# Two-layer trunk mixing forgetting attention, retention, convolutional feed-forward and gated embeddings

A Trainium2 kernel in Tile, and a series of changes to it. Each change is traced through the code, then its result is given.

Each of two layers multiplies activations by float32r high and low weight halves, accumulating three products per block on TensorE in PSUM tiles `d` and `s`. Generators for the dense projections are woven with generators for four attention pairs (`fox`) and four retention pairs (`ret`), so that the code issues their instructions interleaved. ScalarE and VectorE evacuate PSUM, and with GpSimd they split operands and compute softmax, decay, group norm and gating, while the sync queue moves weights and tiles. SBUF tiles share slots by tag (`mh` 9, `st` 6, `tp` 5, `L` 4, `c` 3, `u` 16). A tile takes its slot at its first write, in code order within its tag, and gives it up after its last reader, which with the tracked data dependences orders the engines.

## The inputs

The reference program's inputs, by name, type and shape:

~~~text
x: float32 [1, 1024, 1024]
p: float32 [2, 1, 1024, 256]
attn_norm_w: float32 [2, 1024]
w_in: float32 [2, 1024, 3592]
forget_bias: float32 [2, 8]
w_out: float32 [2, 1024, 1024]
ffn_norm_w: float32 [2, 1024]
w_up: float32 [2, 1024, 5632]
conv_w: float32 [2, 3, 2816]
conv_b: float32 [2, 2816]
w_down: float32 [2, 2816, 1024]
ple_norm_w: float32 [2, 1024]
w_ple_gate: float32 [2, 1024, 1024]
w_ple_proj: float32 [2, 256, 1024]
final_norm_w: float32 [1024]
~~~

## The kernel

This version passes the check below.

~~~python
from contextlib import ExitStack
import numpy as np
import concourse.bass as bass
import concourse.tile as tile
from concourse import mybir
from concourse._compat import with_exitstack
F32 = mybir.dt.float32
F32R = mybir.dt.float32r
AF = mybir.ActivationFunctionType
ALU = mybir.AluOpType
AX = mybir.AxisListType
PSUM = bass.MemoryType.PSUM
DRAM = bass.MemoryType.DRAM
DEPTH = 2
D = 1024
T = 1024
P = 128
KC = D // P
NB = T // P
HD = 64
NH = 8
DFF = 2816
FC = DFF // P
PLE = 256
EPS = 1e-6
GN_EPS = 1e-5
BIG = 1e30
FVW = 264
DENSE = ("fi1", "fi2", "fv1", "fi3", "rv0", "ri0", "rg0", "ri1", "rv1", "ri2", "rg1", "ri3", "em0")
SPANS = ((6, 42), (42, 83), (83, 122), (132.1, 160), (160, 185), (185, 215), (235.1, 250), (252, 270))
PIECES = ((0,512),(512,512))
NW_ATTN, NW_FFN, NW_PLE, NW_FINAL = 0, 1, 2, 6
@with_exitstack
def trunk(ctx, tc, ap):
    nc = tc.nc
    const = ctx.enter_context(tc.tile_pool(name="const", bufs=1))
    sb = ctx.enter_context(tc.tile_pool(name="sb", bufs=1))
    ps = ctx.enter_context(tc.tile_pool(name="ps", bufs=1, space=PSUM))
    dr = ctx.enter_context(tc.tile_pool(name="dr", bufs=2, space=DRAM))
    BUFS = dict(st=6, tp=5, L=4, c=3, u=16, mh=9)
    def G(tag, name, dt=F32, shape=(P, T)):
        return sb.tile(list(shape), dt, name=name, tag=tag, bufs=BUFS[tag])
    def dpsum():
        return ps.tile([P, T], F32, name="d", tag="d", bufs=2)
    def spsum():
        return ps.tile([P, 512], F32, name="s", tag="s", bufs=4)
    def hb(name, dt=F32):
        return sb.tile([P, 512], dt, name=name, tag="hb", bufs=4)
    def small(name, shape, dt=F32, bufs=2):
        return sb.tile(list(shape), dt, name=name, tag=name, bufs=bufs)
    def cload(name, shape, src):
        t = const.tile(list(shape), F32, name=name)
        nc.sync.dma_start(t, src)
        return t
    def split(dst_hi, dst_lo, src, eng=None):
        nc.scalar.copy(dst_hi, src)
        (eng or nc.vector).tensor_tensor(dst_lo, src, dst_hi.bitcast(F32), op=ALU.subtract)
    def split_scaled(dst_hi, dst_lo, src, scale):
        nc.scalar.activation(dst_hi, src, AF.Copy, scale=scale)
        nc.vector.scalar_tensor_tensor(dst_lo, src, scale, dst_hi.bitcast(F32), op0=ALU.mult, op1=ALU.subtract)
    def load_w(src, kk, width, eng):
        raw = sb.tile([P, kk, width], F32, name="wr", tag="wr", bufs=2)
        nc.sync.dma_start(raw, src)
        hi = sb.tile([P, kk, width], F32R, name="wh", tag="wh", bufs=2)
        lo = sb.tile([P, kk, width], F32R, name="wl", tag="wl", bufs=2)
        split(hi, lo, raw, eng)
        return hi, lo
    def weight_order():
        V, G_ = nc.vector, nc.gpsimd
        for l in range(DEPTH):
            qk = lambda j: (ap["wqk"][l, j], KC, P, G_)
            tm = lambda j: [(ap["wtm"][l, j, i], 4, 256, G_) for i in range(2)]
            fv0 = [(ap["wfv"][l][i], 4, FVW, G_) for i in range(2)]
            specs = {"fi": lambda i: [qk(i), qk(4 + i)], "fv": lambda i: tm(0), "ri": lambda i: [qk(8 + i), qk(12 + i)],
                     "rv": lambda i: tm(1 + i), "rg": lambda i: tm(3 + i),
                     "em": lambda i: [(ap["wproj"][l, j], 8, P, V) for j in range(2)]}
            yield from specs["fi"](0) + fv0
            for d in DENSE:
                yield from specs[d[:2]](int(d[2]))
            yield from [(ap["wout"][l, m], KC, P, V) for m in range(KC)]
            for kind, at in ffn_order:
                if kind == "up":
                    yield from [(ap["wup"][l, at], KC, P, V), (ap["wup"][l, FC + at], KC, P, V)]
                else:
                    rows = ap["wdown"][l, at[0] * P:(at[-1] + 1) * P, :].rearrange("(o p) n -> p o n", p=P)
                    cols = D // len(at)
                    yield from [(rows[:, :, i * cols:(i + 1) * cols], len(at), cols, V) for i in range(len(at))]
            for _ in range(len(PIECES) if l + 1 == DEPTH else 1):
                yield from [(ap["wgate"][l, m], KC, P, G_ if m % 2 else V) for m in range(KC)]
    groups = [[2 * g, 2 * g + 1] for g in range(FC // 2)]
    ffn_order = []
    for j in range(FC):
        ffn_order.append(("up", j))
        late = FC - 1 if j >= FC - 2 else j
        if late % 2 == 0 and j:
            ffn_order.append(("down", groups[j // 2 - 1]))
    ffn_order += [("down", g) for g in groups[-2:]]
    order = weight_order()
    ahead = []
    def fetch():
        for spec in order:
            ahead.append(load_w(*spec))
            return
    def weights():
        fetch()
        return ahead.pop(0)
    def mm_fm(outs, whi, wlo, xhi, xlo, start, stop):
        for x, s in ((xhi, start), (xlo, False)):
            for h in range(2):
                nc.tensor.matmul(outs[h], whi, x[:, h * 512:(h + 1) * 512], start=s, stop=False)
        for h in range(2):
            nc.tensor.matmul(outs[h], wlo, xhi[:, h * 512:(h + 1) * 512], start=False, stop=stop)
    def g_dense_fm(w, x, got, base=0, n=KC):
        d = dpsum()
        outs = [d[:, 0:512], d[:, 512:1024]]
        for k in range(n):
            mm_fm(outs, w[0][:, base + k, :], w[1][:, base + k, :], x[k][0], x[k][1], k == 0, k == n - 1)
            yield 1.3
        got.append(d)
    def dense_fm(w, x):
        got = []
        for _ in g_dense_fm(w, x, got):
            pass
        return got[0]
    def mm_tm(o, x, b, k, hi, lo, start, stop):
        tok = slice(b * P, (b + 1) * P)
        nc.tensor.matmul(o, x[k][0][:, tok], hi, start=start, stop=False)
        nc.tensor.matmul(o, x[k][0][:, tok], lo, start=False, stop=False)
        nc.tensor.matmul(o, x[k][1][:, tok], hi, start=False, stop=stop)
    def g_dense_tm(x, evac):
        ds = [dpsum(), dpsum()]
        for i in range(2):
            hi, lo = weights()
            for b in range(NB):
                o = ds[b // 4][:, (b % 4) * 256:(b % 4 + 1) * 256]
                for k in range(4):
                    mm_tm(o, x, b, 4 * i + k, hi[:, k, :], lo[:, k, :], i == 0 and k == 0 and b % 2 == 0, i == 1 and k == 3 and b % 2 == 1)
                if i == 1 and b % 2 == 1:
                    for bb in (b - 1, b):
                        evac(bb, ds[bb // 4][:, (bb % 4) * 256:(bb % 4 + 1) * 256])
                yield 1.3
    def dense_tm_wide(x, width, evac):
        w0 = weights()
        w1 = weights()
        for b in range(NB):
            if b % 2 == 0:
                d = dpsum()
            o = d[:, (b % 2) * 512:(b % 2) * 512 + width]
            for k in range(KC):
                hi, lo = (w0, w1)[k // 4]
                mm_tm(o, x, b, k, hi[:, k % 4, :], lo[:, k % 4, :], k == 0, k == KC - 1)
            evac(b, o)
    class Stats:
        def __init__(self, width=T):
            self.ssq = None
            self.n = 0
            self.width = width
        def add(self, h, room):
            if self.ssq is None:
                self.ssq = G("c", "ssq", F32, (P, self.width))
            at = 0
            for t in room:
                n = t.shape[-1]
                c = slice(at, at + n)
                at += n
                if self.n == 0:
                    nc.scalar.activation(self.ssq[:, c], h[:, c], AF.Square)
                else:
                    nc.scalar.activation(t, h[:, c], AF.Square)
                    nc.vector.tensor_tensor(self.ssq[:, c], self.ssq[:, c], t, op=ALU.add)
            self.n += 1
        def finish(self, tag="rb"):
            nb = self.width // P
            s = spsum()
            for b in range(nb):
                nc.tensor.matmul(s[:, b:b + 1], self.ssq[:, b * P:(b + 1) * P], ones[:, 0:1], start=True, stop=True)
            rc = small("rc", [P, NB])
            nc.vector.tensor_scalar(rc[:, 0:nb], s[:, 0:nb], 1.0 / D, EPS, op0=ALU.mult, op1=ALU.add)
            nc.gpsimd.tensor_tensor(rc[:, 0:nb], rc[:, 0:nb], mhalf[:, 0:nb], op=ALU.pow)
            rb = sb.tile([P, T], F32, name="rb", tag="rb", bufs=1) if tag == "rb" else hb(tag)
            for at in range(0, nb, 4):
                w = min(4, nb - at)
                s = spsum()
                for j in range(w):
                    nc.tensor.matmul(s[:, j * P:(j + 1) * P], rc[:, at + j:at + j + 1].to_broadcast([P, P]), ident, start=True, stop=True)
                nc.scalar.copy(rb[:, at * P:(at + w) * P], s[:, 0:w * P])
            return rc, rb
    def make_u(h, scale):
        hi, lo = G("u", "uh", F32R), G("u", "ul", F32R)
        split_scaled(hi, lo, h, scale)
        return hi, lo
    nw = cload("nw", [P, 7, KC], ap["nw"])
    fetch()
    x_raw = []
    for k in range(KC):
        if k == 2:
            fetch()
        t = G("mh", "x")
        nc.sync.dma_start(t, ap["xT"][k])
        x_raw.append(t)
    ident = cload("ident", [P, P], ap["ident"])
    upper = cload("upper", [P, P], ap["upper"])
    maskf = hb("maskf")
    nc.sync.dma_start(maskf[:, 0:P], ap["mask"])
    fbias = const.tile([P, DEPTH, NH], F32, name="fbias")
    nc.sync.dma_start(fbias, ap["fbias"].unsqueeze(0).to_broadcast([P, DEPTH, NH]))
    convp = cload("convp", [P, DEPTH, FC, 4], ap["conv"])
    ones = const.tile([P, P], F32, name="ones")
    nc.gpsimd.memset(ones, 1.0)
    mhalf = const.tile([P, 16], F32, name="mhalf")
    nc.gpsimd.memset(mhalf, -0.5)
    def forget_rows(flog):
        n = NB * NH
        room = hb("fr")
        e, den, z, acc, lf2, tot2, cum = (room[:, i * n:(i + 1) * n] for i in range(7))
        x = flog.rearrange("p b h -> p (b h)")
        nc.vector.tensor_scalar(e, x, -1.0, None, op0=ALU.mult)
        nc.vector.tensor_tensor(e, e, x, op=ALU.min)
        nc.scalar.activation(e, e, AF.Exp)
        nc.vector.tensor_scalar(den, e, 2.0, None, op0=ALU.add)
        nc.vector.reciprocal(den, den)
        nc.vector.tensor_tensor(e, e, den, op=ALU.mult)
        nc.vector.tensor_tensor(z, e, e, op=ALU.mult)
        terms = [2.0 / (2 * i + 1) for i in range(9)]
        nc.vector.tensor_scalar(acc, z, terms[8], terms[7], op0=ALU.mult, op1=ALU.add)
        for i in range(6, -1, -1):
            nc.vector.tensor_tensor(acc, acc, z, op=ALU.mult)
            nc.vector.tensor_scalar(acc, acc, terms[i], None, op0=ALU.add)
        nc.vector.tensor_tensor(acc, acc, e, op=ALU.mult)
        nc.vector.scalar_tensor_tensor(lf2.rearrange("p (h b) -> p h b", h=NH), flog.rearrange("p b h -> p h b"), 0.0,
                                       acc.rearrange("p (b h) -> p h b", h=NH), op0=ALU.min, op1=ALU.subtract)
        s = spsum()
        nc.tensor.matmul(s[:, 0:n], upper, lf2, start=True, stop=True)
        nc.tensor.matmul(s[:, 128:128 + n], ones, lf2, start=True, stop=True)
        tot = tot2.rearrange("p (h b) -> p h b", h=NH)
        nc.vector.memset(tot[:, :, 0:1], 0.0)
        t3 = s[:, 128:128 + n].rearrange("p (h b) -> p h b", b=NB)
        for b in range(1, NB):
            nc.vector.tensor_tensor(tot[:, :, b:b + 1], tot[:, :, b - 1:b], t3[:, :, b - 1:b], op=ALU.add)
        nc.vector.tensor_tensor(cum, s[:, 0:n], tot2, op=ALU.add)
        s2 = spsum()
        nc.tensor.transpose(s2[0:n, 0:P], cum, ident)
        rows = small("f_r", [n, P], bufs=1)
        nc.scalar.copy(rows, s2[0:n, 0:P])
        scratch = dr.tile([NH, NB * P], F32, name="cum_rows")
        nc.sync.dma_start(scratch.rearrange("h (b t) -> (h b) t", t=P), rows)
        return scratch
    def stack_pair(qd, kd, rb):
        q = G("tp", "qs")
        nc.vector.scalar_tensor_tensor(q, qd, -(HD ** -0.5), rb, op0=ALU.mult, op1=ALU.mult)
        qh, ql = G("tp", "qh", F32R), G("tp", "ql", F32R)
        split(qh, ql, q, nc.gpsimd)
        k = G("tp", "ks")
        nc.vector.tensor_tensor(k, kd, rb, op=ALU.mult)
        kh, kl = G("tp", "kh", F32R), G("tp", "kl", F32R)
        split(kh, kl, k, nc.gpsimd)
        out = []
        halves = (slice(0, HD), slice(HD, P))
        for h in range(2):
            qq, ka, kb = G("st", "qq", F32R), G("st", "ka", F32R), G("st", "kb", F32R)
            own, oth = halves[h], halves[1 - h]
            for dst, src in ((qq[own], qh[own]), (qq[oth], ql[own]), (ka[own], kh[own]), (ka[oth], kh[own]),
                             (kb[own], kl[own]), (kb[oth], kl[own])):
                nc.sync.dma_start(dst.bitcast(F32), src.bitcast(F32))
            out.append((qq, ka, kb))
        return out
    def fox_scores(L, i, qq, ka, kb, yb):
        n = (i + 1) * P
        mn = small("mn", [P, 2], bufs=6)
        qs = slice(i * P, (i + 1) * P)
        ng = (n + 511) // 512
        for g in range(ng):
            lo, hi = g * 512, min(n, (g + 1) * 512)
            s = spsum()
            w = hi - lo
            last = hi == n
            nc.tensor.matmul(s[:, 0:w], qq[:, qs], ka[:, lo:hi], start=True, stop=False)
            nc.tensor.matmul(s[:, 0:w], qq[:, qs], kb[:, lo:hi], start=False, stop=not last)
            if last:
                nc.tensor.matmul(s[:, w - P:w], identr, maskr, start=False, stop=True)
            nc.vector.tensor_tensor_reduce(
                out=L[:, lo:hi], in0=s[:, 0:w], in1=yb[:, lo:hi], scale=1.0,
                scalar=3e38 if g == 0 else mn[:, 0:1], op0=ALU.add, op1=ALU.min, accum_out=mn[:, g:g + 1])
        sm = small("fsum", [P, 1], bufs=6)
        nc.scalar.activation(L[:, 0:n], L[:, 0:n], AF.Exp, scale=-1.0, bias=mn[:, ng - 1:ng], accum_out=sm)
        nc.vector.reciprocal(sm, sm)
        if i % 2 == 0:
            nc.scalar.activation(L[:, 0:n], L[:, 0:n], AF.Copy, scale=sm)
        else:
            nc.vector.tensor_scalar(L[:, 0:n], L[:, 0:n], sm, None, op0=ALU.mult)
    class FoxStep:
        def __init__(self, h, r, ops, yb, vst, mixed):
            self.h, self.r, self.ops, self.yb, self.vst, self.mixed = h, r, ops, yb, vst, mixed
            self.room = 1 if r < 2 else 2
            self.probs = None
            self.av = None
        def scores(self, q):
            i = 2 * self.r + q
            if q == 0:
                t = [G("L", "L") for _ in range(self.room)]
                if self.room == 1:
                    n = (i + 1) * P
                    self.probs = [t[0][:, 0:n], t[0][:, n:2 * n + P]]
                else:
                    self.probs = t
            fox_scores(self.probs[q], i, *self.ops, self.yb)
            return 0.25 + (i + 1) * 0.108
        def turn(self, kp):
            s = spsum()
            w = 512 if kp < self.r else 384
            for q in range(2):
                for kk in range(2):
                    kb = 2 * kp + kk
                    p = self.probs[q][:, kb * P:(kb + 1) * P] if kb <= 2 * self.r + q else None
                    if kb == 2 * self.r + 1:
                        if q == 1:
                            nc.tensor.transpose(s[:, 256:384], p, ident)
                    else:
                        nc.tensor.transpose(s[:, kk * 256 + q * P:kk * 256 + (q + 1) * P], p, ident)
            hi, lo = hb("pth", F32R), hb("ptl", F32R)
            nc.scalar.copy(hi[:, 0:w], s[:, 0:w])
            nc.vector.tensor_tensor(lo[:, 0:w], s[:, 0:w], hi[:, 0:w].bitcast(F32), op=ALU.subtract)
            return hi, lo
        def values(self, kp, pts):
            if kp == 0:
                self.av = spsum()
            av, vst, r, h = self.av, self.vst, self.r, self.h
            for kk in range(2):
                kb = 2 * kp + kk
                for n, pt in enumerate(pts):
                    if kb == 2 * r + 1:
                        nc.tensor.matmul(av[:, P:256], vst[:, kb, :], pt[:, 256:384], start=False, stop=n == 1)
                    else:
                        nc.tensor.matmul(av[:, 0:256], vst[:, kb, :], pt[:, kk * 256:(kk + 1) * 256],
                                         start=kb == 0 and n == 0, stop=False)
            if kp == r:
                own = slice(h * HD, (h + 1) * HD)
                oth = slice((1 - h) * HD, (2 - h) * HD)
                tmp = small("avt", [P, 256], bufs=1)
                nc.scalar.copy(tmp[own], av[oth, 0:256])
                nc.vector.tensor_tensor(self.mixed[own, r * 256:(r + 1) * 256], av[own, 0:256], tmp[own], op=ALU.add)
    def g_fox_pair(ops, vst, scratch, pair, mixed):
        steps = []
        for h in range(2):
            yb = G("c", "yb")
            nc.sync.dma_start(yb, scratch[2 * pair + h:2 * pair + h + 1, :].to_broadcast([P, T]))
            steps += [FoxStep(h, r, ops[h], yb, vst[h], mixed) for r in range(4)]
        todo = [(st, q) for st in steps for q in range(2)]
        free = BUFS["L"]
        lag = None
        for n, st in enumerate(steps):
            for kp in range(st.r + 1):
                while todo:
                    nx, q = todo[0]
                    ahead_by = steps.index(nx) - n
                    if ahead_by > 2 or (q == 0 and free < nx.room) or (ahead_by > 0 and kp * 2 + 2 < q + ahead_by):
                        break
                    todo.pop(0)
                    free -= nx.room if q == 0 else 0
                    yield nx.scores(q)
                    if ahead_by > 0:
                        break
                pts = st.turn(kp)
                yield 0.46
                if lag is not None:
                    lag[0].values(*lag[1:])
                    yield 0.44
                lag = (st, kp, pts)
            free += st.room
        lag[0].values(*lag[1:])
        yield 0.44
    def rope(d, cs, sn, dec, out):
        sw = G("tp", "sw")
        for a, b in ((0, 32), (32, 0), (64, 96), (96, 64)):
            nc.scalar.copy(sw[a:a + 32, :], d[b:b + 32, :])
        nc.vector.tensor_tensor(out, d, cs, op=ALU.mult)
        nc.vector.tensor_tensor(sw, sw, sn, op=ALU.mult)
        nc.vector.tensor_tensor(out, out, sw, op=ALU.add)
        o3 = out.rearrange("p (c i) -> p c i", i=P)
        nc.vector.tensor_tensor(o3, o3, dec.unsqueeze(1).to_broadcast([P, NB, P]), op=ALU.mult)
    def g_retention(dec, qn, kn, v, rg, mixed, tail):
        kz = [G("L", "kz0"), G("L", "kz1")]
        for h in range(2):
            r0, z0 = h * HD, (1 - h) * HD
            nc.gpsimd.memset(kz[h][z0:z0 + HD, :], 0.0)
            nc.scalar.copy(kz[h][r0:r0 + HD, :], kn[r0:r0 + HD, :])
        kt = G("tp", "kt")
        for g in range(2):
            s = spsum()
            for j in range(4):
                c = 4 * g + j
                nc.tensor.transpose(s[:, j * P:(j + 1) * P], kn[:, c * P:(c + 1) * P], ident)
            nc.scalar.copy(kt[:, g * 512:(g + 1) * 512], s)
            yield 0.46
        state = [None]
        sms = []
        y = None
        lag = 2
        def chunk(c):
            cs = slice(c * P, (c + 1) * P)
            sc = spsum()
            for h in range(2):
                nc.tensor.matmul(sc[:, h * P:(h + 1) * P], kz[h][:, cs], qn[:, cs], start=True, stop=True)
            if c < NB - 1:
                nc.tensor.matmul(sc[:, 256:384], kt[:, cs], v[:, c, :], start=True, stop=True)
                new = small("state", [P, P], bufs=4)
                if state[-1] is None:
                    nc.vector.tensor_tensor(new, sc[:, 256:384], dec[:, 2, :], op=ALU.mult)
                else:
                    nc.vector.tensor_tensor(new, sc[:, 256:384], state[-1], op=ALU.add)
                    nc.vector.tensor_tensor(new, new, dec[:, 2, :], op=ALU.mult)
                state.append(new)
            sm = small("sm", [P, 2, P], bufs=3)
            nc.vector.tensor_tensor(sm, sc[:, 0:256].rearrange("p (h i) -> p h i", h=2),
                                    upper.unsqueeze(1).to_broadcast([P, 2, P]), op=ALU.mult)
            sms.append(sm)
        def inner(c):
            nonlocal y
            if c % 4 == 0:
                y = spsum()
            yc = y[:, c % 4 * P:(c % 4 + 1) * P]
            if c:
                nc.tensor.matmul(yc, qn[:, c * P:(c + 1) * P], state[c], start=True, stop=False)
            for h in range(2):
                hs = slice(h * HD, (h + 1) * HD)
                nc.tensor.matmul(yc[:, hs], sms[c][:, h, :], v[:, c, hs], start=c == 0 and h == 0, stop=h == 1)
            if c % 4 == 3:
                tail.append(group_norm(c // 4, y))
        def group_norm(g, y):
            y3 = y.rearrange("p (g e) -> p g e", e=HD)
            mean = small("gmean", [P, 8])
            nc.vector.tensor_reduce(mean, y3, axis=AX.X, op=ALU.add)
            nc.vector.tensor_scalar(mean, mean, 1.0 / HD, None, op0=ALU.mult)
            yn = hb("yn")
            yn3 = yn.rearrange("p (g e) -> p g e", e=HD)
            nc.vector.tensor_tensor(yn3, y3, mean.unsqueeze(2).to_broadcast([P, 8, HD]), op=ALU.subtract)
            sq = hb("ysq")
            nc.scalar.activation(sq, yn, AF.Square)
            var = small("gvar", [P, 8])
            nc.vector.tensor_reduce(var, sq.rearrange("p (g e) -> p g e", e=HD), axis=AX.X, op=ALU.add)
            nc.vector.tensor_scalar(var, var, 1.0 / HD, GN_EPS, op0=ALU.mult, op1=ALU.add)
            nc.gpsimd.tensor_tensor(var, var, mhalf[:, 0:8], op=ALU.pow)
            nc.vector.tensor_tensor(yn3, yn3, var.unsqueeze(2).to_broadcast([P, 8, HD]), op=ALU.mult)
            nc.vector.tensor_tensor(yn, yn, rg()[:, 4 * g:4 * g + 4, :].rearrange("p c e -> p (c e)"), op=ALU.mult)
            def turn():
                s = spsum()
                for j in range(4):
                    nc.tensor.transpose(s[:, j * P:(j + 1) * P], yn[:, j * P:(j + 1) * P], ident)
                nc.scalar.copy(mixed[:, g * 512:(g + 1) * 512], s)
            return turn
        for c in range(NB + lag):
            if c < NB:
                chunk(c)
                yield 0.68
            if c in (1, 6) and tail:
                tail.pop(0)()
                yield 0.46
            if c >= lag:
                inner(c - lag)
                yield 0.66
    stats = Stats()
    u = []
    for k in range(KC):
        u.append(make_u(x_raw[k], nw[:, 2 * NW_ATTN, k:k + 1]))
    for k in range(KC):
        stats.add(x_raw[k], [x_raw[k]])
    identr = const.tile([P, P], F32R, name="identr")
    nc.scalar.copy(identr, ident)
    maskr = const.tile([P, P], F32R, name="maskr")
    nc.scalar.copy(maskr, maskf[:, 0:P])
    h = None
    h_dram = ap["xT"]
    for l in range(DEPTH):
        mixed = [None] * 8
        flog = small("flog", [P, NB, NH], bufs=1)
        def evac_v(b, s, vst):
            for i in range(4):
                o = (i % 2) * HD
                nc.scalar.activation(vst[i][:, b, o:o + HD], s[:, i * HD:(i + 1) * HD], AF.Copy, scale=rc[:, b:b + 1])
                nc.vector.scalar_tensor_tensor(
                    vst[i][:, b, HD - o:2 * HD - o], s[:, i * HD:(i + 1) * HD], rc[:, b:b + 1],
                    vst[i][:, b, o:o + HD].bitcast(F32), op0=ALU.mult, op1=ALU.subtract)
        def evac_vf(b, s):
            evac_v(b, s, vst)
            nc.vector.scalar_tensor_tensor(flog[:, b, :], s[:, 256:264], rc[:, b:b + 1], fbias[:, l, :],
                                           op0=ALU.mult, op1=ALU.add)
        def g_chunk(use):
            got = []
            yield from g_dense_fm(weights(), u, got)
            use(got[0])
        def g_fox_in(pair):
            got = []
            yield from g_chunk(got.append)
            yield from g_chunk(got.append)
            fox_ops[pair] = stack_pair(*got, rb)
        def g_fox_v():
            vst.extend(G("mh", "vst", F32R, (P, NB, P)) for _ in range(4))
            yield from g_dense_tm(u, lambda b, s: evac_v(b, s, vst[4:]))
        def g_ret_in(pair):
            if pair == 0:
                cs, sn = G("c", "cs"), G("c", "sn")
                nc.sync.dma_start(cs, ap["cos"])
                nc.sync.dma_start(sn, ap["sin"])
                nc.vector.tensor_tensor(cs, cs, rb, op=ALU.mult)
                nc.vector.tensor_tensor(sn, sn, rb, op=ALU.mult)
                ret_tab[0:2] = [cs, sn]
            dec = small("dec", [P, 3, P])
            nc.sync.dma_start(dec, ap["dec"][pair])
            ops = [dec]
            for i in range(2):
                t = G("tp", "qn" if i == 0 else "kn")
                yield from g_chunk(lambda d: rope(d, *ret_tab, dec[:, i, :], t))
                ops.append(t)
            ret_ops[pair] = ops
        def g_ret_v(tag, kind):
            dst = [G(tag, kind, F32, (P, NB, P)) for _ in range(2)]
            def evac(b, s):
                for i in range(2):
                    nc.scalar.activation(dst[i][:, b, :], s[:, i * P:(i + 1) * P], AF.Copy, scale=rc[:, b:b + 1])
            yield from g_dense_tm(u, evac)
            if kind == "rg":
                for i in range(2):
                    nc.scalar.activation(dst[i], dst[i], AF.Silu)
            ret_v[kind] = ret_v.get(kind, []) + dst
        def g_embed():
            pr = []
            for k in range(2):
                raw = sb.tile([P, 1, T], F32, name="wr", tag="wr", bufs=2)
                nc.sync.dma_start(raw[:, 0, :], ap["pT"][l, k])
                hi, lo = G(("st", "mh")[k], "ph", F32R), G(("st", "c")[k], "pl", F32R)
                split(hi, lo, raw[:, 0, :])
                pr.append((hi, lo))
            for m in range(KC):
                if m % 4 == 0:
                    w = weights()
                got = []
                yield from g_dense_fm(w, pr, got, 2 * (m % 4), 2)
                t = G("L", "ppt")
                nc.scalar.copy(t, got[0])
                nc.sync.dma_start(pp[m], t)
        def weave(dense, units):
            pos, n, now, done = 0.0, 0, None, 0.0
            while dense is not None or n < len(units):
                start, end, time, make = units[n] if n < len(units) else (1e9, 2e9, 1.0, None)
                if dense is None or (pos >= start and done / time <= (pos - start) / (end - start)):
                    if now is None:
                        now = make()
                    step = next(now, None)
                    if step is None:
                        now, done = None, 0.0
                        n += 1
                    else:
                        done += step
                else:
                    step = next(dense, None)
                    if step is None:
                        dense = None
                    else:
                        pos += step
        def chain(*parts):
            for p in parts:
                yield from p
        def fox(pair):
            mixed[pair] = G("mh", "mixed")
            return g_fox_pair(fox_ops[pair], vst[2 * pair:2 * pair + 2], scratch, pair, mixed[pair])
        def ret(pair):
            mixed[4 + pair] = G("mh", "mixed")
            return g_retention(*ret_ops[pair], ret_v["rv"][pair], lambda: ret_v["rg"][pair], mixed[4 + pair], tail)
        fox_ops, ret_ops, ret_v, ret_tab, vst, tail = {}, {}, {}, [], [], []
        pp = dr.tile([KC, P, T], F32, name="pp")
        qd = dense_fm(weights(), u)
        rc, rb = stats.finish()
        kd = dense_fm(weights(), u)
        fox_ops[0] = stack_pair(qd, kd, rb)
        vst.extend(G("mh", "vst", F32R, (P, NB, P)) for _ in range(4))
        dense_tm_wide(u, FVW, evac_vf)
        scratch = forget_rows(flog)
        makers = {"fi": lambda i: g_fox_in(i), "fv": lambda i: g_fox_v(), "ri": lambda i: g_ret_in(i),
                  "rv": lambda i: g_ret_v(("mh", "st")[i], "rv"), "rg": lambda i: g_ret_v(("mh", "st")[i], "rg"),
                  "em": lambda i: g_embed()}
        units = [(a, e, 27.0, lambda i=i: fox(i)) for i, (a, e) in enumerate(SPANS[:4])]
        units += [(a, e, 12.5, lambda i=i: ret(i)) for i, (a, e) in enumerate(SPANS[4:])]
        weave(chain(*(makers[d[:2]](int(d[2])) for d in DENSE)), units)
        while tail:
            tail.pop(0)()
        room = [("tp", "tp"), ("tp", "c"), ("st", "st"), ("st", "st"), ("L", "L"), ("L", "L"), ("st", "st"), ("tp", "tp")]
        mx = []
        for c in range(8):
            mx.append((G(room[c][0], "mxh", F32R), G(room[c][1], "mxl", F32R)))
            split(*mx[c], mixed[c])
        h = []
        for m in range(KC):
            h.append(G("mh", "h"))
            nc.sync.dma_start(h[m], h_dram[m])
        stats = Stats()
        u2 = []
        for m in range(KC):
            d = dense_fm(weights(), mx)
            nc.vector.tensor_tensor(h[m], d, h[m], op=ALU.add)
            u2.append(make_u(h[m], nw[:, 2 * NW_FFN + l, m:m + 1]))
            stats.add(h[m], [d])
        u = u2
        rb = None
        def up(j):
            nonlocal rb
            ad = dense_fm(weights(), u)
            if rb is None:
                _, rb = stats.finish()
            a = G("L", "a", F32, (P, T + 2))
            nc.gpsimd.memset(a[:, 0:2], 0.0)
            nc.vector.tensor_tensor(a[:, 2:], ad, rb, op=ALU.mult)
            gd = dense_fm(weights(), u)
            c = G("L", "conv")
            cw = convp[:, l, j, :]
            nc.scalar.activation(c, a[:, 2:], AF.Identity, scale=cw[:, 2:3], bias=cw[:, 3:4])
            nc.vector.scalar_tensor_tensor(c, a[:, 1:T + 1], cw[:, 1:2], c, op0=ALU.mult, op1=ALU.add)
            nc.vector.scalar_tensor_tensor(c, a[:, 0:T], cw[:, 0:1], c, op0=ALU.mult, op1=ALU.add)
            nc.scalar.activation(c, c, AF.Gelu)
            z = G("L", "z")
            nc.vector.tensor_tensor(z, gd, rb, op=ALU.mult)
            nc.vector.tensor_tensor(z, z, c, op=ALU.mult)
            tag = "tp" if j == FC - 1 else "st"
            zh, zl = G(tag, "zh", F32R), G(tag, "zl", F32R)
            split(zh, zl, z)
            return zh, zl
        def down(zs, last):
            n = len(zs)
            for m in range(KC):
                if m % (KC // n) == 0:
                    w = weights()
                mc = slice(m % (KC // n) * P, (m % (KC // n) + 1) * P)
                outs = [spsum(), spsum()]
                for k in range(n):
                    mm_fm(outs, w[0][:, k, mc], w[1][:, k, mc], zs[k][0], zs[k][1], k == 0, k == n - 1)
                for i in range(2):
                    hs = h[m][:, i * 512:(i + 1) * 512]
                    nc.vector.tensor_tensor(hs, outs[i], hs, op=ALU.add)
                if last:
                    u2.append(make_u(h[m], nw[:, 2 * NW_PLE + l, m:m + 1]))
        z = {}
        u2 = []
        for kind, at in ffn_order:
            if kind == "up":
                z[at] = up(at)
            else:
                down([z.pop(j) for j in at], at is groups[-1])
        stats = Stats()
        for m in range(KC):
            stats.add(h[m], [G("L", "hsq")])
        u = u2
        if l + 1 < DEPTH:
            nstats = Stats()
            h_dram = dr.tile([KC, P, T], F32, name="hd")
            for m in range(KC):
                pt = G("tp", "ppt")
                nc.sync.dma_start(pt, pp[m])
                d = dense_fm(weights(), u)
                if m == 0:
                    _, rb = stats.finish()
                sg = G("L", "sg")
                nc.vector.tensor_tensor(sg, d, rb, op=ALU.mult)
                nc.scalar.activation(sg, sg, AF.Sigmoid)
                nc.vector.tensor_tensor(sg, sg, pt, op=ALU.mult)
                nc.vector.tensor_tensor(h[m], h[m], sg, op=ALU.add)
                nstats.add(h[m], [sg])
                nc.sync.dma_start(h_dram[m], h[m])
            stats = nstats
            u = [make_u(h[m], nw[:, 2 * NW_ATTN + l + 1, m:m + 1]) for m in range(KC)]
    def final_norm(pstats, t):
        _, frb = pstats.finish("frb")
        n = t.stop - t.start
        for m in range(KC):
            o = G("st", "o", F32, (P, n))
            nc.vector.scalar_tensor_tensor(o, h[m][:, t], nw[:, NW_FINAL, m:m + 1], frb[:, 0:n], op0=ALU.mult, op1=ALU.mult)
            nc.sync.dma_start(ap["out"][m][:, t], o)
    rest = None
    for at, n in PIECES:
        t = slice(at, at + n)
        pstats = Stats(n)
        for m in range(KC):
            pt = G("tp", "ppt", F32, (P, n))
            nc.sync.dma_start(pt, pp[m][:, t])
            whi, wlo = weights()
            s = (dpsum() if m % 2 else spsum())[:, 0:n]
            for k in range(KC):
                nc.tensor.matmul(s, whi[:, k, :], u[k][0][:, t], start=k == 0, stop=False)
                nc.tensor.matmul(s, whi[:, k, :], u[k][1][:, t], start=False, stop=False)
                nc.tensor.matmul(s, wlo[:, k, :], u[k][0][:, t], start=False, stop=k == KC - 1)
            if m == 3 and rest is not None:
                final_norm(*rest)
                rest = None
            if at == 0 and m == 0:
                _, rb = stats.finish()
            sg = G("L", "sg", F32, (P, n))
            nc.vector.tensor_tensor(sg, s, rb[:, t], op=ALU.mult)
            nc.scalar.activation(sg, sg, AF.Sigmoid)
            nc.vector.tensor_tensor(sg, sg, pt, op=ALU.mult)
            hp = h[m][:, t]
            nc.vector.tensor_tensor(hp, hp, sg, op=ALU.add)
            pstats.add(hp, [sg])
        rest = (pstats, t)
    final_norm(*rest)
def _tables():
    f = np.float32
    inv = f(10000.0) ** (-np.arange(0, HD, 2, dtype=f) / f(HD))
    ang = np.arange(T, dtype=f)[:, None] * inv[None, :]
    c, s = np.cos(ang).T.astype(f), np.sin(ang).T.astype(f)
    cos = np.concatenate([c] * 4, 0)
    sin = np.concatenate([-s, s, -s, s], 0)
    lg = np.log1p(-np.exp2(-5.0 - np.arange(NH)))
    i = np.arange(P)
    qd = np.exp(lg[:, None] * (i + 1.0))
    kd = np.exp(-lg[:, None] * (i + 1.0)) * HD ** -0.5
    gd = np.exp(lg * P)
    rows = lambda a: np.repeat(a.reshape(4, 2, 1, -1), HD, 2).reshape(4, P, -1)
    blk = np.kron(np.eye(2), np.ones((HD, HD)))
    g = rows(np.repeat(gd[:, None], P, 1)) * blk
    tt = np.arange(P)
    upper = (tt[None, :] >= tt[:, None])
    mask = np.where(tt[None, :] > tt[:, None], BIG, 0.0)
    out = dict(cos=cos, sin=sin, dec=np.stack([rows(qd), rows(kd), g], 2), ident=np.eye(P), upper=upper, mask=mask)
    return {k: np.ascontiguousarray(v, dtype=f) for k, v in out.items()}
def _cols(w):
    L, K, M = w.shape
    return w.reshape(L, K // P, P, M // P, P).transpose(0, 3, 2, 1, 4)
def _units(w):
    L, K, M = w.shape
    return w.reshape(L, 2, 4, P, M).transpose(0, 1, 3, 2, 4)
def kernel(**inputs):
    import concourse.bacc as bacc
    from concourse.bass_utils import run_bass_kernel_spmd
    a = {k: np.asarray(v) for k, v in inputs.items()}
    w_in = a["w_in"]
    fq, fk, fv, fl, rq, rk, rv, rg = np.split(w_in, [512, 1024, 1536, 1544, 2056, 2568, 3080], axis=2)
    cp = lambda v: v.reshape(v.shape[0], KC, P).transpose(2, 0, 1)
    nw = np.concatenate([cp(a["attn_norm_w"]), cp(a["ffn_norm_w"]), cp(a["ple_norm_w"]), cp(a["final_norm_w"][None])], 1)
    conv = np.concatenate([a["conv_w"], a["conv_b"][:, None]], 1).reshape(DEPTH, 4, FC, P).transpose(3, 0, 2, 1)
    arrays = dict(
        xT=a["x"].reshape(T, D).T.reshape(KC, P, T),
        pT=a["p"].reshape(DEPTH, T, PLE).transpose(0, 2, 1).reshape(DEPTH, 2, P, T),
        wqk=np.concatenate([_cols(w) for w in (fq, fk, rq, rk)], 1),
        wfv=_units(np.concatenate([fv[:, :, :256], fl], 2)),
        wtm=np.stack([_units(w) for w in (fv[:, :, 256:], rv[:, :, :256], rv[:, :, 256:], rg[:, :, :256], rg[:, :, 256:])], 1),
        wout=_cols(a["w_out"]),
        wup=_cols(a["w_up"]),
        wgate=_cols(a["w_ple_gate"]),
        wdown=a["w_down"],
        wproj=_cols(a["w_ple_proj"]).reshape(DEPTH, 2, 4, P, 2, P).transpose(0, 1, 3, 2, 4, 5).reshape(DEPTH, 2, P, 8, P),
        nw=nw,
        conv=conv,
        fbias=a["forget_bias"],
        **_tables(),
    )
    arrays = {k: np.ascontiguousarray(v) for k, v in arrays.items()}
    nc = bacc.Bacc("TRN2", target_bir_lowering=False, num_devices=1, dynamic_dma_scratch_size=1024)
    ap = {n: nc.dram_tensor(f"in_{n}_dram", v.shape, mybir.dt.from_np(v.dtype), kind="ExternalInput").ap() for n, v in arrays.items()}
    ap["out"] = nc.dram_tensor("out_0_dram", [KC, P, T], F32, kind="ExternalOutput").ap()
    with tile.TileContext(nc) as tc:
        trunk(tc, ap)
    r = run_bass_kernel_spmd(nc, [{f"in_{n}_dram": v for n, v in arrays.items()}], core_ids=[0])
    o = r.results[0]["out_0_dram"]
    return np.ascontiguousarray(o.reshape(D, T).T).reshape(1, T, D)
~~~

## The check

Each version is built for the chip and then run in the instruction-level simulator with its race detector on. The run must end, and the outputs must be finite and agree with the reference within bounds. A version can fail by a data race (a PSUM bank conflict among them), a semaphore race, a deadlock, NaN or inf, wrong values, a read of memory that it has not written, or a refusal by the build. The simulator fills memory that was never written with NaN and refuses most reads of bytes that still belong to an earlier tile. Tile gives a tile its slot at its first write; tiles of one tag take their slots in the order in which the code first writes them, while other ready work may be reordered; a deadlock over slots is found when the kernel is built.

## Change 1, to the kernel above

~~~diff
--- before.py
+++ after.py
@@ -27,7 +27,7 @@
 BIG = 1e30
 FVW = 264
 DENSE = ("fi1", "fi2", "fv1", "fi3", "rv0", "ri0", "rg0", "ri1", "rv1", "ri2", "rg1", "ri3", "em0")
-SPANS = ((6, 42), (42, 83), (83, 122), (132.1, 160), (160, 185), (185, 215), (235.1, 250), (252, 270))
+SPANS = ((6, 42), (42, 83), (83, 122), (122, 160), (160, 185), (185, 215), (230, 250), (252, 270))
 PIECES = ((0,512),(512,512))
 NW_ATTN, NW_FFN, NW_PLE, NW_FINAL = 0, 1, 2, 6
 @with_exitstack
@@ -441,7 +441,7 @@
             nc.vector.tensor_scalar(var, var, 1.0 / HD, GN_EPS, op0=ALU.mult, op1=ALU.add)
             nc.gpsimd.tensor_tensor(var, var, mhalf[:, 0:8], op=ALU.pow)
             nc.vector.tensor_tensor(yn3, yn3, var.unsqueeze(2).to_broadcast([P, 8, HD]), op=ALU.mult)
-            nc.vector.tensor_tensor(yn, yn, rg()[:, 4 * g:4 * g + 4, :].rearrange("p c e -> p (c e)"), op=ALU.mult)
+            nc.vector.tensor_tensor(yn, yn, rg[:, 4 * g:4 * g + 4, :].rearrange("p c e -> p (c e)"), op=ALU.mult)
             def turn():
                 s = spsum()
                 for j in range(4):
@@ -527,7 +527,7 @@
             for k in range(2):
                 raw = sb.tile([P, 1, T], F32, name="wr", tag="wr", bufs=2)
                 nc.sync.dma_start(raw[:, 0, :], ap["pT"][l, k])
-                hi, lo = G(("st", "mh")[k], "ph", F32R), G(("st", "c")[k], "pl", F32R)
+                hi, lo = G("st", "ph", F32R), G("st", "pl", F32R)
                 split(hi, lo, raw[:, 0, :])
                 pr.append((hi, lo))
             for m in range(KC):
@@ -565,14 +565,14 @@
             return g_fox_pair(fox_ops[pair], vst[2 * pair:2 * pair + 2], scratch, pair, mixed[pair])
         def ret(pair):
             mixed[4 + pair] = G("mh", "mixed")
-            return g_retention(*ret_ops[pair], ret_v["rv"][pair], lambda: ret_v["rg"][pair], mixed[4 + pair], tail)
+            return g_retention(*ret_ops[pair], ret_v["rv"][pair], ret_v["rg"][pair], mixed[4 + pair], tail)
         fox_ops, ret_ops, ret_v, ret_tab, vst, tail = {}, {}, {}, [], [], []
         pp = dr.tile([KC, P, T], F32, name="pp")
         qd = dense_fm(weights(), u)
         rc, rb = stats.finish()
         kd = dense_fm(weights(), u)
         fox_ops[0] = stack_pair(qd, kd, rb)
-        vst.extend(G("mh", "vst", F32R, (P, NB, P)) for _ in range(4))
+        vst[0:4] = [G("mh", "vst", F32R, (P, NB, P)) for _ in range(4)]
         dense_tm_wide(u, FVW, evac_vf)
         scratch = forget_rows(flog)
         makers = {"fi": lambda i: g_fox_in(i), "fv": lambda i: g_fox_v(), "ri": lambda i: g_ret_in(i),
@@ -583,7 +583,7 @@
         weave(chain(*(makers[d[:2]](int(d[2])) for d in DENSE)), units)
         while tail:
             tail.pop(0)()
-        room = [("tp", "tp"), ("tp", "c"), ("st", "st"), ("st", "st"), ("L", "L"), ("L", "L"), ("st", "st"), ("tp", "tp")]
+        room = [("L", "L"), ("tp", "tp"), ("tp", "c"), ("st", "st"), ("st", "st"), ("st", "st"), ("L", "L"), ("tp", "tp")]
         mx = []
         for c in range(8):
             mx.append((G(room[c][0], "mxh", F32R), G(room[c][1], "mxl", F32R)))
~~~

The change starts `fox(3)` and `ret(2)` earlier in `SPANS`, looks up `ret_v["rg"]` when `ret` is called, puts all embedding `ph`/`pl` tiles in `st`, fills `vst` by slice assignment and reorders `room`. Two things are to be checked: whether `mixed[3]` and both rg0 tiles obtain `mh` slots in their first-write order, and whether four `ph`/`pl` tiles obtain `st` slots beside the rv1/rg1 tiles.

Every dense entry makes 16 yields of 1.3, so it adds 20.8 to `pos`. rg0 spans 124.8 to 145.6, and its first evacuation falls at 136.5. `fox(2)` is exhausted at 126.1; `fox(3)` starts there and first writes `mixed[3]` at 127.4. The nine `mh` slots are then held by three `mixed` tiles, two rv0 tiles and `vst[4:8]`. `fox(2)` has finished with `vst[4]` and `vst[5]`, whose slots go to `mixed[3]` and the first rg0 tile. The second waits for `vst[6]`, last read by head 0 of `fox(3)`. That head needs neither `d` nor another `mh` slot, so it finishes and frees it.

In `st`, rv1 and rg1 hold four slots and the first `ph`/`pl` pair makes six. `ret(2)` starts at 230.1, after the step that assigns rg1 to `ret_v[kind]`. At 249.6, before `g_embed` starts, it issues `inner(7)`, its last read of one rv1 and one rg1 tile. Those two slots serve the second pair.

`vst` is empty at the slice assignment, and `room` still asks for 4 `L`, 5 `tp`, 6 `st` and 1 `c`.

Verdict: it passes the check.

Result: the version passed the check.

## Change 2, on top of change 1

~~~diff
--- before.py
+++ after.py
@@ -71,12 +71,9 @@
             qk = lambda j: (ap["wqk"][l, j], KC, P, G_)
             tm = lambda j: [(ap["wtm"][l, j, i], 4, 256, G_) for i in range(2)]
             fv0 = [(ap["wfv"][l][i], 4, FVW, G_) for i in range(2)]
-            specs = {"fi": lambda i: [qk(i), qk(4 + i)], "fv": lambda i: tm(0), "ri": lambda i: [qk(8 + i), qk(12 + i)],
-                     "rv": lambda i: tm(1 + i), "rg": lambda i: tm(3 + i),
-                     "em": lambda i: [(ap["wproj"][l, j], 8, P, V) for j in range(2)]}
-            yield from specs["fi"](0) + fv0
-            for d in DENSE:
-                yield from specs[d[:2]](int(d[2]))
+            yield from [qk(0), qk(4)] + fv0 + [qk(1), qk(5), qk(2), qk(6)] + tm(0) + [qk(3), qk(7)]
+            yield from tm(1) + [qk(8), qk(12)] + tm(3) + [qk(9), qk(13), qk(10), qk(14)] + tm(2) + tm(4) + [qk(11), qk(15)]
+            yield from [(ap["wproj"][l, i], 8, P, V) for i in range(2)]
             yield from [(ap["wout"][l, m], KC, P, V) for m in range(KC)]
             for kind, at in ffn_order:
                 if kind == "up":
@@ -473,7 +470,7 @@
     for l in range(DEPTH):
         mixed = [None] * 8
         flog = small("flog", [P, NB, NH], bufs=1)
-        def evac_v(b, s, vst):
+        def evac_v(b, s):
             for i in range(4):
                 o = (i % 2) * HD
                 nc.scalar.activation(vst[i][:, b, o:o + HD], s[:, i * HD:(i + 1) * HD], AF.Copy, scale=rc[:, b:b + 1])
@@ -481,7 +478,7 @@
                     vst[i][:, b, HD - o:2 * HD - o], s[:, i * HD:(i + 1) * HD], rc[:, b:b + 1],
                     vst[i][:, b, o:o + HD].bitcast(F32), op0=ALU.mult, op1=ALU.subtract)
         def evac_vf(b, s):
-            evac_v(b, s, vst)
+            evac_v(b, s)
             nc.vector.scalar_tensor_tensor(flog[:, b, :], s[:, 256:264], rc[:, b:b + 1], fbias[:, l, :],
                                            op0=ALU.mult, op1=ALU.add)
         def g_chunk(use):
@@ -494,8 +491,8 @@
             yield from g_chunk(got.append)
             fox_ops[pair] = stack_pair(*got, rb)
         def g_fox_v():
-            vst.extend(G("mh", "vst", F32R, (P, NB, P)) for _ in range(4))
-            yield from g_dense_tm(u, lambda b, s: evac_v(b, s, vst[4:]))
+            vst[0:4] = [G("mh", "vst", F32R, (P, NB, P)) for _ in range(4)]
+            yield from g_dense_tm(u, evac_v)
         def g_ret_in(pair):
             if pair == 0:
                 cs, sn = G("c", "cs"), G("c", "sn")
@@ -538,35 +535,32 @@
                 t = G("L", "ppt")
                 nc.scalar.copy(t, got[0])
                 nc.sync.dma_start(pp[m], t)
-        def weave(dense, units):
-            pos, n, now, done = 0.0, 0, None, 0.0
-            while dense is not None or n < len(units):
-                start, end, time, make = units[n] if n < len(units) else (1e9, 2e9, 1.0, None)
-                if dense is None or (pos >= start and done / time <= (pos - start) / (end - start)):
-                    if now is None:
-                        now = make()
-                    step = next(now, None)
+        def weave(att, dense, t_att, t_dense):
+            at = dt = 0.0
+            while att is not None or dense is not None:
+                if dense is None or (att is not None and at / t_att <= dt / t_dense):
+                    step = next(att, None)
                     if step is None:
-                        now, done = None, 0.0
-                        n += 1
+                        att = None
                     else:
-                        done += step
+                        at += step
                 else:
                     step = next(dense, None)
                     if step is None:
                         dense = None
                     else:
-                        pos += step
+                        dt += step
         def chain(*parts):
             for p in parts:
                 yield from p
         def fox(pair):
             mixed[pair] = G("mh", "mixed")
-            return g_fox_pair(fox_ops[pair], vst[2 * pair:2 * pair + 2], scratch, pair, mixed[pair])
+            p2 = 2 * (pair % 2)
+            return g_fox_pair(fox_ops[pair], vst[p2:p2 + 2], scratch, pair, mixed[pair])
         def ret(pair):
             mixed[4 + pair] = G("mh", "mixed")
             return g_retention(*ret_ops[pair], ret_v["rv"][pair], ret_v["rg"][pair], mixed[4 + pair], tail)
-        fox_ops, ret_ops, ret_v, ret_tab, vst, tail = {}, {}, {}, [], [], []
+        fox_ops, ret_ops, ret_v, ret_tab, vst, tail = {}, {}, {}, [], [None] * 4, []
         pp = dr.tile([KC, P, T], F32, name="pp")
         qd = dense_fm(weights(), u)
         rc, rb = stats.finish()
@@ -575,12 +569,16 @@
         vst[0:4] = [G("mh", "vst", F32R, (P, NB, P)) for _ in range(4)]
         dense_tm_wide(u, FVW, evac_vf)
         scratch = forget_rows(flog)
-        makers = {"fi": lambda i: g_fox_in(i), "fv": lambda i: g_fox_v(), "ri": lambda i: g_ret_in(i),
-                  "rv": lambda i: g_ret_v(("mh", "st")[i], "rv"), "rg": lambda i: g_ret_v(("mh", "st")[i], "rg"),
-                  "em": lambda i: g_embed()}
-        units = [(a, e, 27.0, lambda i=i: fox(i)) for i, (a, e) in enumerate(SPANS[:4])]
-        units += [(a, e, 12.5, lambda i=i: ret(i)) for i, (a, e) in enumerate(SPANS[4:])]
-        weave(chain(*(makers[d[:2]](int(d[2])) for d in DENSE)), units)
+        TF, TR = 27.0, 12.5
+        CH, TM = 10.4, 20.8
+        weave(fox(0), g_fox_in(1), TF, 2 * CH)
+        weave(fox(1), chain(g_fox_in(2), g_fox_v()), TF, 2 * CH + TM)
+        weave(fox(2), g_fox_in(3), TF, 2 * CH)
+        weave(fox(3), chain(g_ret_v("mh", "rv"), g_ret_in(0), g_ret_v("mh", "rg")), TF, 2 * CH + 2 * TM)
+        weave(ret(0), g_ret_in(1), TR, 2 * CH)
+        weave(ret(1), chain(g_ret_in(2), g_ret_v("st", "rv"), g_ret_v("st", "rg")), TR, 2 * CH + 2 * TM)
+        weave(ret(2), g_ret_in(3), TR, 2 * CH)
+        weave(ret(3), g_embed(), TR, 2 * CH)
         while tail:
             tail.pop(0)()
         room = [("L", "L"), ("tp", "tp"), ("tp", "c"), ("st", "st"), ("st", "st"), ("st", "st"), ("L", "L"), ("tp", "tp")]
~~~

The change replaces the span-driven `weave` with eight paired calls, writes out the weight order literally, and reuses `vst[0:4]` for the second group of value tiles. Two things are to be checked: whether `weight_order` yields weights in the order in which the woven generators call `weights()`, and whether each `fox` call reads its own pair's tiles when `g_fox_v` rebinds `vst[0:4]`.

`weights()` hands out specs strictly in list order, and inside the weaves only the dense operand calls it. After `[qk(0), qk(4)] + fv0`, the calls take qk 1, 5; then 2, 6 and `tm(0)`; then 3, 7. `weave(fox(3), ...)` takes `tm(1)`, qk 8, 12 and `tm(3)`. The `ret` weaves take qk 9, 13; then 10, 14, `tm(2)`, `tm(4)`; then 11, 15; then two `wproj` blocks. The literal list has exactly this sequence.

`vst[p2:p2 + 2]` copies two tile references when `fox` is called. `fox(1)` is called as an argument, before the chain reaches `g_fox_v`, so it keeps the old entries 2 and 3. `g_fox_v` then replaces all four, and `evac_v` writes the new ones. `fox(2)` and `fox(3)` are called in later weaves and copy those.

At that replacement `mh` needs two old `vst`, two `mixed` and four new tiles: eight of nine, because `fox(0)` is exhausted. In `weave(fox(3), ...)` four `mixed`, two `vst`, two rv0 and two rg0 tiles make ten; the second rg0 tile waits for the value tile of head 0 of `fox(3)`, and that head needs neither `d` nor another `mh` slot, so it finishes and frees it. At `g_embed`, `ret(2)` is exhausted, so two rv1/rg1 tiles and four `ph`/`pl` tiles make six in `st`.

Verdict: it passes the check.

Result: the version passed the check.

## Change 3, on top of change 1

~~~diff
--- before.py
+++ after.py
@@ -562,7 +562,8 @@
                 yield from p
         def fox(pair):
             mixed[pair] = G("mh", "mixed")
-            return g_fox_pair(fox_ops[pair], vst[2 * pair:2 * pair + 2], scratch, pair, mixed[pair])
+            p2 = 2 * (pair % 2)
+            return g_fox_pair(fox_ops[pair], vst[p2:p2 + 2], scratch, pair, mixed[pair])
         def ret(pair):
             mixed[4 + pair] = G("mh", "mixed")
             return g_retention(*ret_ops[pair], ret_v["rv"][pair], ret_v["rg"][pair], mixed[4 + pair], tail)
@@ -572,7 +573,7 @@
         rc, rb = stats.finish()
         kd = dense_fm(weights(), u)
         fox_ops[0] = stack_pair(qd, kd, rb)
-        vst[0:4] = [G("mh", "vst", F32R, (P, NB, P)) for _ in range(4)]
+        vst.extend(G("mh", "vst", F32R, (P, NB, P)) for _ in range(4))
         dense_tm_wide(u, FVW, evac_vf)
         scratch = forget_rows(flog)
         makers = {"fi": lambda i: g_fox_in(i), "fv": lambda i: g_fox_v(), "ri": lambda i: g_ret_in(i),
~~~

The change makes `fox` select value tiles with `p2 = 2 * (pair % 2)` and fills the first four `vst` entries with `extend` in place of slice assignment. Two things are to be checked: whether `vst[p2:p2 + 2]` names the tiles that hold each pair's values for all four pairs, and whether `g_fox_v` and `evac_v` write the entries that `fox(2)` and `fox(3)` read.

`vst` starts empty, so `extend` gives entries 0 to 3, and `g_fox_v` appends 4 to 7, filled through `vst[4:]`. `p2` is 0, 2, 0, 2, so `fox(2)` and `fox(3)` reread entries 0 to 3, the values of pairs 0 and 1. Entries 4 to 7 have no reader but `evac_v` itself. Those wrong values are a second fault; slots are settled earlier, at build.

`mh` has nine slots. `mixed[1]` is first written at `pos` 48.1 and entry 4 at 53.3, so four `vst`, two `mixed` and entries 4 to 6 fill them. Entry 7 waits. The `mixed` tiles are read after the weave. Entries 4 to 6 still need block 1, which shares a PSUM bank with block 0; ScalarE and VectorE accesses there are serialized behind entry 7's write.

Entries 0 and 1 wait for `fox(2)`, entries 2 and 3 for `fox(3)` after it. `fox(2)` must write `mixed[2]`, queued in `mh` behind entry 7. Its stalled add keeps the single `avt` slot, so every `av` stays; four fill `s` before the `r` = 3 turns finish. Entry 0 is never released, and the circle closes.

Verdict: it deadlocks.

Result: the version deadlocked.

~~~text
DeadlockException: Deadlock detected!
Tile dec_4430 (needed by I-4431, InstDMACopy from kernel.py::508) is waiting for a slot of tag 'dec' (without tag= or offset=, a tile's tag is its name) of pool 'sb' (bufs=2); all of that tag's slots are held by dec_2828, dec_3717.
Tile wh_1670 (needed by I-1672, InstTensorCopy from kernel.py::56) is waiting for a slot of tag 'wh' (without tag= or offset=, a tile's tag is its name) of pool 'sb' (bufs=2); all of that tag's slots are held by wh_1182, wh_1400.
Tile wr_2112 (needed by I-2113, InstDMACopy from kernel.py::63) is waiting for a slot of tag 'wr' (without tag= or offset=, a tile's tag is its name) of pool 'sb' (bufs=2); all of that tag's slots are held by wr_1668, wr_1941.
[cut]
~~~
